# A change to a kernel

A Trainium2 kernel in Tile for eight cores. Each change is traced through the code before it is run; then its result is given, and at the end why.

## The inputs

From the reference program:

~~~python
D_MODEL = 2048
BATCH = 1
SEQ = 256
DEPTH = 2
N_MIXERS = 2
N_GDN_LAYERS = (DEPTH + 1) // 2
N_DSA_LAYERS = DEPTH // 2
GDN_QK_HEADS = 16
GDN_V_HEADS = 32
GDN_DK = 128
GDN_DV = 128
GDN_CONV = 4
GDN_CHUNK = 64
GDN_QK_W = GDN_QK_HEADS * GDN_DK
GDN_V_W = GDN_V_HEADS * GDN_DV
GDN_IN_W = 2 * GDN_QK_W + 2 * GDN_V_W + 2 * GDN_V_HEADS
DSA_HEADS = 16
DSA_KV_HEADS = 4
DSA_GROUP = DSA_HEADS // DSA_KV_HEADS
DSA_DH = 128
IDX_HEADS = 16
IDX_DIM = 128
TOPK_MAX = 256
Q_BLOCK = 128
DSA_IN_W = DSA_HEADS * DSA_DH + 2 * DSA_KV_HEADS * DSA_DH + IDX_HEADS * IDX_DIM + IDX_DIM + IDX_HEADS
N_BUCKETS = 32
MAX_DISTANCE = 128
D_FF = 5120
FFN_CONV = 3
PLE_DIM = 256
DN_ALPHA = (2.0 * DEPTH) ** 0.25
DN_BETA = (8.0 * DEPTH) ** -0.25
LN_EPS = 1e-5
RMS_EPS = 1e-6
kernel_name = "hybrid_gdn_dsa_convglu_deepnorm"
~~~

The reference program's inputs, by name, type and shape, before any split over the cores:

~~~text
x: bfloat16 [1, 256, 2048]
p: bfloat16 [2, 1, 256, 256]
gdn_w_in: bfloat16 [1, 2048, 12352]
gdn_conv_w: bfloat16 [1, 4, 8192]
gdn_a_log: bfloat16 [1, 32]
gdn_dt_bias: bfloat16 [1, 32]
gdn_norm_g: bfloat16 [1, 128]
gdn_w_o: bfloat16 [1, 4096, 2048]
dsa_w_in: bfloat16 [1, 2048, 5264]
dsa_kidx_ln_g: bfloat16 [1, 128]
dsa_kidx_ln_b: bfloat16 [1, 128]
dsa_w_o: bfloat16 [1, 2048, 2048]
rel_bias: bfloat16 [32, 16]
ln1_g: bfloat16 [2, 2048]
ln1_b: bfloat16 [2, 2048]
ffn_w_gate: bfloat16 [2, 2048, 5120]
ffn_w_up: bfloat16 [2, 2048, 5120]
ffn_conv_w: bfloat16 [2, 3, 5120]
ffn_w_down: bfloat16 [2, 5120, 2048]
ln2_g: bfloat16 [2, 2048]
ln2_b: bfloat16 [2, 2048]
ple_w_proj: bfloat16 [2, 256, 2048]
ple_w_gate: bfloat16 [2, 2048, 2048]
~~~

## The kernel

This version passes the check below. Parts that the changes do not touch are left out, as marked.

~~~python
import math
from contextlib import ExitStack
import ml_dtypes
import numpy as np
import concourse.bass as bass
from concourse import mybir
AF = mybir.ActivationFunctionType
ALU = mybir.AluOpType
AX = mybir.AxisListType
BF = mybir.dt.bfloat16
F32 = mybir.dt.float32
G8 = [list(range(8))]
ALPHA = (2.0 * 2) ** 0.25
LN_EPS = 1e-5
RMS_EPS = 1e-6
NEG = -1e30
def input_shard_spec():
    ax = ("core_a", "core_b", "hbm")
    return {
        "gdn_a_log": (None, ax),
        "gdn_dt_bias": (None, ax),
        "gdn_w_o": (None, None, ax),
# ... lines 23 to 31 left out
def _buckets():
    d = np.arange(256)
    df = np.maximum(d, 1).astype(np.float32)
    large = 16 + (np.log(df / np.float32(16)) / np.float32(math.log(8.0)) * np.float32(16)).astype(np.int32)
    return np.where(d < 16, d, np.minimum(large, 31))
def _consts():
# ... lines 38 to 41 left out
    for l in range(7):
        b = 1 << l
        same = (i[:, None] // (2 * b)) == (i[None, :] // (2 * b))
        levels.append(same & ((i[:, None] // b) % 2 == 1) & ((i[None, :] // b) % 2 == 0))
    triu = (i[:, None] <= i[None, :])
    blocks = [ident, anti] + levels + [triu]
    cb = np.concatenate([np.asarray(b, np.float32) for b in blocks], 1)
    e = np.zeros((36, 8, 128), np.float32)
    for h in range(4):
# ... lines 51 to 56 left out
    bf = ml_dtypes.bfloat16
    return cb.astype(bf), np.ascontiguousarray(ident.astype(np.float32)), e.reshape(36, -1), oh.astype(bf)
def kernel(tc, ins, outs):
    nc = tc.nc
    V, S, T, P = nc.vector, nc.scalar, nc.tensor, nc.gpsimd
# ... lines 62 to 66 left out
    held = []
    def wload(dst, src, depth=3, gate=None):
        i = nc.sync.dma_start(out=dst, in_=src)
        if gate is not None:
            held[:] = [gate] * depth
        if held:
            tc.add_manual_dep(i.ins, held.pop().ins.name, dep, reason="weight queue")
        elif len(queue) >= depth:
            tc.add_manual_dep(i.ins, queue[-depth].ins.name, dep, reason="weight queue")
        queue.append(i)
    with (
        tc.sbuf_pool(name="wts", bufs=1) as wp,
        tc.sbuf_pool(name="cst", bufs=1) as cp,
        tc.sbuf_pool(name="gth", bufs=1) as gp,
        tc.psum_pool(name="psA", bufs=5) as psA,
        tc.psum_pool(name="psB", bufs=2) as psB,
        tc.psum_pool(name="psS", bufs=1) as psS,
        tc.tile_pool(name="drm", bufs=1, space=bass.MemoryType.DRAM) as dp,
# ... lines 85 to 87 left out
    ):
        def pa(shape, dt=F32):
            return psA.tile(shape, dt, name="pa", tag="pa")
        def pb(shape=(128, 256), dt=F32):
            return psB.tile(list(shape), dt, name="pb", tag="pb")
        def pss(shape, dt=F32):
            return psS.tile(shape, dt, name="pss", tag="pss")
        def rsqrt(dst, src, eps):
            V.tensor_scalar(dst, src, eps, None, ALU.add)
            P.tensor_tensor(dst, dst, mhalf[:, 0:1].to_broadcast([128, dst.shape[1]]), ALU.pow)
        mhalf = cp.tile([128, 1], F32, name="mhalf")
        P.memset(mhalf[:], -0.5)
        ones = cp.tile([128, 1], BF, name="ones")
        V.memset(ones[:], 1.0)
        ones128 = cp.tile([128, 1], BF, name="ones128")
        V.memset(ones128[:], 1.0 / 128)
        expo = cp.tile([128, 2], F32, name="expo")
# ... lines 105 to 108 left out
        tp = tpool.__enter__()
        cb = cp.tile([128, 10, 128], BF, name="cb")
        cbd = nc.inline_tensor(cb_np, "cb_const")
        Q = nc.sync
        S.dma_start(out=cb[:, 0, :], in_=cbd[:, 0:128])
        al = cp.tile([4, 2], BF, name="al")
        P.dma_start(out=al[:, 0:1], in_=ins["gdn_a_log"].rearrange("o h -> h o"))
        P.dma_start(out=al[:, 1:2], in_=ins["gdn_dt_bias"].rearrange("o h -> h o"))
        xt = [gp.tile([128, 2048], BF, name=f"xt{t}", tag=f"gy{t}") for t in range(2)]
        for t in range(2):
            (Q if t == 0 else S).dma_start(out=xt[t][:], in_=ins["x"][0, t * 128:(t + 1) * 128, :])
        w_in = ins["gdn_w_in"][0]
        gin = [wp.tile([128, 16, 512], BF, name=f"gin{a}", tag=f"A{a}") for a in range(3)]
        def gin_load(c0, src, parts=2):
            o = c0 % 512
            v = src.rearrange("(k p) n -> p k n", p=128)
            st = 16 // parts
            for a in range(parts):
                wload(gin[c0 // 512][:, a * st:(a + 1) * st, o:o + 256], v[:, a * st:(a + 1) * st, :], depth=3)
        wab = tp.tile([128, 16, 64], BF, name="wab", tag="wab")
        Q.dma_start(out=wab[:], in_=w_in[:, 12288:12352].rearrange("(k p) n -> p k n", p=128))
        cw = tp.tile([4, 18, 128], BF, name="cw")
        wab2 = tp.tile([128, 16, 36], BF, name="wab2")
# ... lines 132 to 134 left out
        P.dma_start(out=cw[:, 2:4, :].rearrange("t j p -> t (j p)"), in_=gcw[:, bass.ds(pid * 256 + 2048, 256)])
        P.dma_start(out=cw[:, 0:2, :].rearrange("t j p -> t (j p)"), in_=gcw[:, bass.ds(pid * 256, 256)])
        P.dma_start(out=cw[:, 4:8, :].rearrange("t j p -> t (j p)"), in_=gcw[:, bass.ds(pid * 512 + 4096, 512)])
        idf = cp.tile([128, 128], F32, name="idf")
# ... lines 139 to 142 left out
        e36 = tp.tile([36, 8, 128], F32, name="e36")
        Q.dma_start(out=e36[:].rearrange("p a b -> p (a b)"), in_=nc.inline_tensor(e_np, "e_const")[:, :])
        gin_load(256, w_in[:, bass.ds(pid * 256, 256)])
        Q.dma_start(out=cb[:, 1:, :].rearrange("p a b -> p (a b)"), in_=cbd[:, 128:])
        ident, anti = cb[:, 0, :], cb[:, 1, :]
        triu = cb[:, 9, :]
        gin_load(512, w_in[:, bass.ds(pid * 512 + 4096, 256)])
        gin_load(768, w_in[:, bass.ds(pid * 512 + 4352, 256)])
        lnr = tp.tile([2, 4, 2, 128], BF, name="lnr")
        lnf = tp.tile([128, 128], BF, name="lnf")
# ... lines 153 to 155 left out
        mcol = cp.tile([128, 3], BF, name="mcol")
# ... lines 157 to 160 left out
        xo = tp.tile([128, 2, 256], BF, name="xo")
        Q.dma_start(out=xo[:], in_=ins["x"][0][:, bass.ds(pid * 256, 256)].rearrange("(t p) d -> p t d", p=128))
        gin_load(1280, w_in[:, bass.ds(pid * 512 + 8448, 256)])
        pr = cp.tile([128, 2, 2, 256], BF, name="pr")
        Q.dma_start(out=pr[:], in_=ins["p"].rearrange("l o (t q) d -> q l (o t) d", q=128))
        oh = cp.tile([32, 256], BF, name="oh")
        Q.dma_start(out=oh[:], in_=nc.inline_tensor(oh_np, "oh_const")[:, :])
        rb = cp.tile([32, 2], BF, name="rb")
        Q.dma_start(out=rb[:], in_=ins["rel_bias"][:, :])
        def split_load(dst, src, k, parts, gate=None):
            v = src.rearrange("(k p) n -> p k n", p=128)
            st = k // parts
            for a in range(parts):
                wload(dst[:, a * st:(a + 1) * st, :], v[:, a * st:(a + 1) * st, :], gate=gate)
                gate = None
        ple_w, ple_p, ffn_w, dn_w = {}, {}, {}, {}
        def load_ffn(l):
            ffn_w[l] = wp.tile([128, 16, 1280], BF, name=f"gu{l}", tag="B")
            for a in range(0, 16, 2):
                for nm, c in (("ffn_w_gate", 0), ("ffn_w_up", 640)):
                    v = ins[nm][l].rearrange("(k p) n -> p k n", p=128)
                    wload(ffn_w[l][:, a:a + 2, c:c + 640], v[:, a:a + 2, :], depth=2 if l else 3)
        def load_dn(l, gate=None):
            dn_w[l] = ap_.tile([128, 40, 256], BF, name=f"dn{l}", tag="C")
            split_load(dn_w[l][:], ins["ffn_w_down"][l], 40, 10 if l else 5, gate)
        load_ffn(0)
        ple_w[0] = wp.tile([128, 16, 256], BF, name="pw0", tag="pw0")
        split_load(ple_w[0][:], ins["ple_w_gate"][0], 16, 2)
        for l in range(2):
            ple_p[l] = wp.tile([128, 2, 256], BF, name=f"pp{l}", tag=f"pp{l}")
            wload(ple_p[l][:], ins["ple_w_proj"][l].rearrange("(k p) n -> p k n", p=128))
        wo0 = wp.tile([128, 32, 256], BF, name="wo0", tag="A0")
        split_load(wo0[:], ins["gdn_w_o"][0], 32, 4)
        xT = gp.tile([128, 16, 256], BF, name="xT", tag="ga")
        for t in range(2):
            for b in range(2):
                ps = pa([128, 8, 128], BF)
                for k in range(8):
                    T.transpose(ps[:, k, :], xt[t][:, (b * 8 + k) * 128:(b * 8 + k + 1) * 128], ident)
                eng = V.tensor_copy if b else S.copy
                eng(xT[:, b * 8:(b + 1) * 8, t * 128:(t + 1) * 128], ps[:])
        V.tensor_copy(wab2[:, :, 0:4], wab[:, :, bass.ds(pid * 4, 4)])
        V.tensor_copy(wab2[:, :, 32:36], wab[:, :, bass.ds(pid * 4 + 32, 4)])
        lnT = cp.tile([128, 4, 2, 2], F32, name="lnT")
        gbT = cp.tile([128, 4, 2, 16], BF, name="gbT")
        folds, dgs = {}, {}
        def fold(key, w, c0s, t, l, part, parts):
            n = len(c0s)
            if part == 0:
                folds[key] = cp.tile([128, n, 2], BF, name="sw", tag=f"sw{n}")
            lo, hi = n * part // parts, n * (part + 1) // parts
            ps = pa([128, hi - lo, 2])
            for i in range(lo, hi):
                for k in range(16):
                    T.matmul(ps[:, i - lo, :], lhsT=w[:, k, c0s[i]:c0s[i] + 128], rhs=gbT[:, t:t + 2, l, k], start=k == 0, stop=k == 15)
            S.copy(folds[key][:, lo:hi, :], ps[:])
        def fold_rows(key):
            sw = folds[key]
            n = sw.shape[1]
            rows_ = cp.tile([2, n, 128], BF, name=key, tag=f"fold{n}")
            for b in range(0, n, 5):
                m = min(5, n - b)
                tr = pa([2, m, 128], BF)
                for i in range(m):
                    T.transpose(tr[:, i, :], sw[:, b + i, :], ident)
                S.copy(rows_[:, b:b + m, :], tr[:])
            folds[key] = rows_
        def fold_ffn(l, part, parts):
            fold(f"fw{l}", ffn_w[l], [c * 640 + i * 128 for i in range(5) for c in range(2)], 0, l, part, parts)
        def fold_ple(l):
            fold(f"pw{l}", ple_w[l], [0, 128], 2, l, 0, 1)
        def fdiag(l):
            dg3 = cp.tile([128, 5, 3, 128], BF, name="dg3", tag="dg3")
            for i in range(5):
                for t in range(3):
                    if l == 0:
                        V.tensor_scalar(dg3[:, i, t, :], ident, cwT[:, 8 + 5 * l + i, t:t + 1], None, ALU.mult)
                    else:
                        S.activation(dg3[:, i, t, :], ident, AF.Copy, scale=cwT[:, 8 + 5 * l + i, t:t + 1])
            return dg3
        accs_ = {}
        def proj(c0, half=None):
            if half in (None, 0):
                accs_[c0] = pb()
            acc = accs_[c0]
            for k in range(0 if half in (None, 0) else 8, 8 if half == 0 else 16):
                T.matmul(acc[:], lhsT=gin[c0 // 512][:, k, c0 % 512:c0 % 512 + 128], rhs=xT[:, k, :], start=k == 0, stop=k == 15)
            return acc
        cwT = cp.tile([128, 18, 4], F32, name="cwT")
        diag = gp.tile([128, 8, 4, 128], BF, name="diag", tag="gx")
        def raw(c0):
            rp = tp.tile([128, 259], BF, name="rp", tag="rp", bufs=3)
            V.memset(rp[:, 0:3], 0.0)
            S.copy(rp[:, 3:259], accs_[c0][:])
            return rp
        def conv_silu(rp, ci, name):
            c = pa([128, 256])
            for t in range(4):
                T.matmul(c[:], lhsT=diag[:, ci, t, :], rhs=rp[:, t:t + 256], start=t == 0, stop=t == 3)
            th = tp.tile([128, 256], F32, name="th", tag="th", bufs=2)
            S.activation(th[:], c[:], AF.Tanh)
            s = tp.tile([128, 256], BF, name=name, tag="sl_" + name, bufs=2)
            V.scalar_tensor_tensor(s[:], th[:], 1.0, c[:], ALU.add, ALU.mult)
            return s
        kT = tp.tile([128, 2, 256], BF, name="kT")
        qT = tp.tile([128, 2, 256], BF, name="qT")
        def sum_rsqrt(sqs, wcol, eps):
            n = len(sqs)
            ss = pss([128, 2 * n])
            for i, sq in enumerate(sqs):
                for c in range(2):
                    T.matmul(ss[:, 2 * i + c:2 * i + c + 1], lhsT=sq[:, c * 128:(c + 1) * 128], rhs=wcol[:, 0:1], start=True, stop=True)
            r = tp.tile([128, 2 * n], F32, name="rn", tag="rn", bufs=3)
            rsqrt(r[:], ss[:], eps)
            return r
        def row_bcast(r):
            n = r.shape[1]
            rb_ = pa([128, n, 128])
            for c in range(n):
                T.matmul(rb_[:, c, :], lhsT=r[:, c:c + 1].to_broadcast([128, 128]), rhs=idf[:], start=True, stop=True)
            return rb_[:].rearrange("p a b -> p (a b)")
        def square(s):
            sq = tp.tile([128, 256], BF, name="sq", tag="sq", bufs=3)
            S.activation(sq[:], s[:], AF.Square)
            return sq
# ... lines 286 to 288 left out
        rows = tp.tile([36, 256], F32, name="rows")
        V.memset(rows[:], 0.0)
        alf = tp.tile([4, 3], F32, name="alf")
        V.tensor_copy(alf[:, 0:2], al[:])
        S.activation(alf[:, 2:3], alf[:, 0:1], AF.Exp)
        u = tp.tile([4, 256], F32, name="u")
        V.tensor_scalar(u[:], acc[0:4, :], alf[:, 1:2], None, ALU.add)
        ua = tp.tile([4, 256], F32, name="ua")
# ... lines 297 to 299 left out
        bt = tp.tile([4, 256], F32, name="bt")
# ... lines 301 to 305 left out
        one4 = tp.tile([4, 128], F32, name="one4")
# ... lines 307 to 312 left out
        ps = pss([128, 18 * 4], BF)
# ... lines 314 to 316 left out
        def diags(*cis):
            for ci in cis:
                for t in range(4):
                    V.tensor_scalar(diag[:, ci, t, :], ident, cwT[:, ci, t:t + 1], None, ALU.mult)
# ... lines 321 to 330 left out
        col = tp.tile([128, 2, 36], F32, name="col")
        ps = pss([128, 2, 36])
# ... lines 333 to 335 left out
        dtl = gp.tile([128, 2, 4, 128], F32, name="dtl", tag="gy1")
        eb1 = tp.tile([128, 4, 128], BF, name="eb1")
        glb = tp.tile([128, 4], F32, name="glb")
        dt = tp.tile([128, 2, 4, 128], BF, name="dt")
        db = tp.tile([128, 2, 4, 128], BF, name="db", tag="wab")
        dm = dt[:].rearrange("p n h c -> p (n h) c")
        lt = tp.tile([128, 2, 4, 128], BF, name="lt")
        X = [tp.tile([128, 4, 128], BF, name=f"x{n}") for n in range(2)]
        XT = [tp.tile([128, 4, 128], BF, name=f"xt{n}") for n in range(2)]
        def spread(o, n):
            ps = pa([128, 4, 128])
            for h in range(4):
                T.matmul(ps[:, h, :], lhsT=e36[:, o + h, :], rhs=rows[:, n * 128:(n + 1) * 128], start=True, stop=True)
            return ps
        def decay(n):
            gb = spread(0, n)
            for h in range(4):
                V.tensor_scalar(dtl[:, n, h, :], gb[:, h, :], col[:, n, h:h + 1], 0.0, ALU.subtract, ALU.min)
            S.activation(dt[:, n].rearrange("p h c -> p (h c)"), dtl[:, n].rearrange("p h c -> p (h c)"), AF.Exp)
            if n == 0:
                V.tensor_copy(glb[:], gb[:, :, 127])
            else:
                S.activation(eb1[:], gb[:], AF.Exp)
# ... lines 359 to 386 left out
        ekd = tp.tile([128, 4], F32, name="ekd")
        V.tensor_tensor(ekd[:], glb[:], col[:, 0, 0:4], ALU.subtract)
        S.activation(ekd[:], ekd[:], AF.Exp)
        ebeta = tp.tile([128, 4], F32, name="ebeta")
# ... lines 391 to 393 left out
        M = {}
        def cols(ap, b, odd):
            return ap.rearrange("p (a two b) -> p a two b", two=2, b=b)[:, :, odd, :]
        def stage_m(l, n):
            b = 1 << l
            ps = pa([128, 4, 64])
            for h in range(4):
                T.matmul(ps[:, h, :], lhsT=lt[:, n, h, :], rhs=cols(X[n][:, h, :], b, 0), start=True, stop=True)
            m = tp.tile([128, 4, 128], BF, name="m", tag=f"m{n}", bufs=2)
            P.memset(m[:], 0.0)
            V.tensor_tensor(cols(m[:].rearrange("p h c -> p (h c)"), b, 0), ps[:].rearrange("p h (a b) -> p (h a) b", b=b), mview(l, b), ALU.mult)
            M[n] = m
        def mview(l, b):
            return half_masks[:, l].rearrange("p h (a b) -> p (h a) b", b=b)
        half_masks = tp.tile([128, 7, 4, 64], BF, name="hm")
# ... lines 409 to 431 left out
        qb = gp.tile([128, 2, 2, 4, 128], BF, name="qb", tag="gy0")
# ... lines 433 to 435 left out
        def vp(h, half):
            proj(512 + h * 128, half)
            if half:
                vraw[h] = raw(512 + h * 128)
        def vfin(h):
            vs = conv_silu(vraw[h], 4 + h, "v")
            def fin():
                v_ps = pss([128, 2, 128], BF)
                for n in range(2):
                    T.transpose(v_ps[:, n, :], vs[:, n * 128:(n + 1) * 128], ident)
                for n in range(2):
                    V.tensor_scalar(bv[:, n, h, :], v_ps[:, n, :], col[:, n, 32 + h:33 + h], None, ALU.mult)
            return fin
        def zp(h, half):
            acc = proj(1024 + h * 128, half)
            if not zs_:
                zs_.append(tp.tile([128, 4, 256], BF, name="zs", tag="lnr"))
            zs = zs_[0]
            if half:
                th = tp.tile([128, 256], F32, name="thz", tag="th", bufs=2)
                S.activation(th[:], acc[:], AF.Tanh, scale=0.5)
                zh = tp.tile([128, 256], F32, name="zh", tag="cv", bufs=2)
                S.activation(zh[:], acc[:], AF.Copy, scale=mcf[:, 3:4])
                V.scalar_tensor_tensor(zs[:, h, :], th[:], 1.0, zh[:], ALU.add, ALU.mult)
        qd = tp.tile([128, 4, 128], BF, name="qd")
        ktok = tp.tile([128, 2, 128], BF, name="ktok")
        def fill_q1():
            r_q.append(sum_rsqrt([qq0, qq1], ones, RMS_EPS))
        def fill_q2():
            V.scalar_tensor_tensor(qT[:].rearrange("p g c -> p (g c)")[:, 0:256], sq0[:], 128.0 ** -0.5, rbq[0][:, 0:256], ALU.mult, ALU.mult)
            V.scalar_tensor_tensor(qT[:].rearrange("p g c -> p (g c)")[:, 256:512], sq1[:], 128.0 ** -0.5, rbq[0][:, 256:512], ALU.mult, ALU.mult)
# ... lines 467 to 482 left out
        mcf = cp.tile([128, 4], F32, name="mcf")
        V.tensor_copy(mcf[:, 0:3], mcol[:])
        V.tensor_scalar(mcf[:, 3:4], mcol[:, 2:3], 0.5, None, ALU.mult)
        xoT = cp.tile([128, 2, 256], F32, name="xoT", tag="xres", bufs=2)
        def fill_params():
            ps = pss([128, 16], BF)
            for t in range(4):
                for j in range(2):
                    o = (t * 2 + j) * 2
                    T.transpose(ps[:, o:o + 2], lnr[:, t, j, :], ident[0:2, 0:2])
            V.tensor_copy(lnT[:].rearrange("p a b c -> p (a b c)"), ps[:])
            ps = pss([128, 128], BF)
            T.transpose(ps[:], lnf[:], ident)
            V.tensor_copy(gbT[:].rearrange("p a b c -> p (a b c)"), ps[:])
        def fill_xo():
            ps = pss([128, 2, 2, 128], BF)
            for j in range(2):
                for t in range(2):
                    T.transpose(ps[:, j, t, :], xo[:, t, j * 128:(j + 1) * 128], ident)
            V.tensor_copy(xoT[:].rearrange("p j (t c) -> p j t c", t=2), ps[:])
# ... lines 503 to 531 left out
        og = [gp.tile([128, 8, 4, 128], BF, name=f"og{n}", tag="gx" if n == 0 else "ga") for n in range(2)]
        rec = {}
        def rec_u0():
            ub = tp.tile([128, 4, 4, 128], BF, name="ub", tag="e36")
            rec["ub"] = ub
            u_ps = pa([128, 4, 128])
            for h in range(4):
                T.matmul(u_ps[:, h, :], lhsT=XT[0][:, h, :], rhs=bv[:, 0, h, :], start=True, stop=True)
            V.tensor_tensor(ub[:, 0], u_ps[:], ekd[:].unsqueeze(2).to_broadcast([128, 4, 128]), ALU.mult)
            S.copy(ub[:, 1], u_ps[:])
        def rec_s():
            ub = rec["ub"]
            s_ps = pa([128, 4, 128])
            for h in range(4):
                T.matmul(s_ps[:, h, :], lhsT=ktok[:, h // 2, :], rhs=ub[:, 0, h, :], start=True, stop=True)
            S.copy(ub[:, 2], s_ps[:])
        def rec_r1():
            ub = rec["ub"]
            ks_ps = pa([128, 4, 128])
            for h in range(4):
                T.matmul(ks_ps[:, h, :], lhsT=kT[:, h // 2, 128:256], rhs=ub[:, 2, h, :], start=True, stop=True)
            r1 = gp.tile([128, 4, 128], F32, name="r1", tag="gy1")
            V.tensor_tensor(r1[:], ks_ps[:], ebeta[:].unsqueeze(2).to_broadcast([128, 4, 128]), ALU.mult)
            r1b = tp.tile([128, 4, 128], BF, name="r1b")
            V.tensor_tensor(r1b[:], bv[:, 1], r1[:], ALU.subtract)
            rec["r1b"] = r1b
        def rec_u1():
            ub, r1b = rec["ub"], rec["r1b"]
            u_ps = pa([128, 4, 128])
            for h in range(4):
                T.matmul(u_ps[:, h, :], lhsT=XT[1][:, h, :], rhs=r1b[:, h, :], start=True, stop=True)
            V.tensor_copy(ub[:, 3, 0:2, :], u_ps[:, 0:2, :])
            S.copy(ub[:, 3, 2:4, :], u_ps[:, 2:4, :])
        def rec_o(n):
            ub = rec["ub"]
            o_ps = pa([128, 4, 128])
            for h in range(4):
                if n == 0:
                    T.matmul(o_ps[:, h, :], lhsT=ub[:, 1, h, :], rhs=qk[:, 0, h, :], start=True, stop=True)
                else:
                    T.matmul(o_ps[:, h, :], lhsT=ub[:, 2, h, :], rhs=qd[:, h, :], start=True, stop=False)
                    T.matmul(o_ps[:, h, :], lhsT=ub[:, 3, h, :], rhs=qk[:, 1, h, :], start=False, stop=True)
            osq = tp.tile([128, 4, 128], BF, name="osq")
            S.activation(osq[:], o_ps[:], AF.Square)
            oz = tp.tile([128, 4, 128], F32, name="oz", tag="cw")
            V.tensor_tensor(oz[:], o_ps[:], zs_[0][:, :, n * 128:(n + 1) * 128], ALU.mult)
            rec["osq"], rec["oz"] = osq, oz
        def rec_n():
            ss = pss([128, 4])
            for h in range(4):
                T.matmul(ss[:, h:h + 1], lhsT=rec["osq"][:, h, :], rhs=ones128[:, 0:1], start=True, stop=True)
            rr = tp.tile([128, 4], F32, name="rn", tag="rn", bufs=3)
            rsqrt(rr[:], ss[:], RMS_EPS)
            rec["rn"] = rr
        def rec_send(cc, n):
            rr = row_bcast(rec["rn"])
            of = gp.tile([128, 512], BF, name="of", tag="of")
            V.tensor_tensor(of[:], rec["oz"][:].rearrange("p h c -> p (h c)"), rr, ALU.mult)
            inc = cc.remote_dma_broadcast_einops(og[n][:].rearrange("p r h c -> p r (h c)"), of[:],
                                                 remote_sem=cc.sems[n], repeat="R p f -> S p R f")
            cc.wait_inc(cc.sems[n], inc, acquire=[og[n][:]])
        LAG = 3
        i = 0
        with tc.collective(replica_groups=G8, shared_outs=[og[0][:], og[1][:]], sems=2) as cc:
            for st in range(7 + LAG):
                work = [(l, n) for l, n in ((st, 0), (st - LAG, 1)) if 0 <= l < 7]
                for l, n in work:
                    stage_m(l, n)
                if i < 16:
                    slot(i)
                    i += 1
                if st == 7:
                    rec_u0()
                elif st == 8:
                    rec_o(0)
                    rec_s()
                elif st == 9:
                    rec_r1()
                for l, n in work:
                    stage_x(l, n)
                if i < 16:
                    slot(i)
                    i += 1
                if st == 8:
                    rec_n()
                elif st == 9:
                    rec_send(cc, 0)
            dgs[0] = fdiag(0)
            fold_ffn(0, 0, 4)
            rec_u1()
            fold_ffn(0, 1, 4)
            rec_o(1)
            fold_ffn(0, 2, 4)
            rec_n()
            wo_acc = [None, None]
            def wo_gdn(t, k0, k1):
                if k0 == 0:
                    wo_acc[t] = pb([128, 2, 128])
                for k in range(k0, k1):
                    for j in range(2):
                        T.matmul(wo_acc[t][:, j, :], lhsT=wo0[:, k, j * 128:(j + 1) * 128], rhs=og[t][:, k // 4, k % 4, :],
                                 start=(k == 0 and j == 0), stop=(k == 31 and j == 1))
# ... lines 634 to 637 left out
        ds = {}
        def dload(t, c0, n, src, gate=None):
            v = src.rearrange("(k p) n -> p k n", p=128)
            for a in (0, 8):
                wload(t[:, a:a + 8, c0:c0 + n], v[:, a:a + 8, :], gate=gate)
                gate = None
        dsq = ds["q"] = wp.tile([128, 16, 512], BF, name="dsq", tag="A1")
        dload(dsq, 0, 256, dw[:, bass.ds(pid * 256 + 3072, 256)])
        dload(dsq, 256, 256, dw[:, bass.ds(pid * 256, 256)])
        def load_mid(gate):
            load_dn(0, gate)
            dsk = ds["k"] = wp.tile([128, 16, 400], BF, name="dsk", tag="A2")
            dso = ds["o"] = wp.tile([128, 16, 512], BF, name="dso", tag="A0")
            dload(dsk, 0, 144, dw[:, 5120:5264])
            dload(dsk, 144, 128, dw[:, bass.ds((pid // 2) * 128 + 2560, 128)])
            dload(dsk, 272, 128, dw[:, bass.ds((pid // 2) * 128 + 2048, 128)])
            dload(dso, 0, 256, ins["dsa_w_o"][0])
            dload(dso, 256, 256, ins["ple_w_gate"][1])
            ple_w[1] = dso[:, :, 256:512]
        tpool.__exit__(None, None, None)
        ap_ = stack.enter_context(tc.sbuf_pool(name="act", bufs=1))
        def hs(t):
            return slice(t * 128, (t + 1) * 128)
        def bcast(cc, sem, dst, src):
            inc = cc.remote_dma_broadcast_einops(dst, src, remote_sem=cc.sems[sem], repeat="R p f -> S p R f")
            cc.wait_inc(cc.sems[sem], inc, acquire=[dst])
        pTs = {}
        def pp_turn(l):
            pT = pTs[l] = ap_.tile([128, 2, 256], BF, name="pT", tag="pT")
            ps = pss([128, 2, 2, 128], BF)
            for k in range(2):
                for t in range(2):
                    T.transpose(ps[:, k, t, :], pr[:, l, t, k * 128:(k + 1) * 128], ident)
            S.copy(pT[:].rearrange("p k (t c) -> p k t c", t=2), ps[:])
        def pp_proj(l):
            pp = ap_.tile([128, 2, 256], F32, name="pp", tag="pp")
            ps = pss([128, 2, 256])
            for j in range(2):
                for k in range(2):
                    T.matmul(ps[:, j, :], lhsT=ple_p[l][:, k, j * 128:(j + 1) * 128], rhs=pTs[l][:, k, :], start=k == 0, stop=k == 1)
            S.activation(pp[:], ps[:], AF.Copy, scale=0.5)
            return pp
        def gcol(t, l, j):
            return lnT[:, t, j, l:l + 1]
        def new_y():
            yg = [gp.tile([128, 8, 256], BF, name=f"yg{t}", tag=f"gy{t}") for t in range(2)]
            sg = [gp.tile([128, 8, 2], F32, name=f"sg{t}", tag=f"sg{t}") for t in range(2)]
            return yg, sg, [None, None]
        def residual_send(cc, sem, t, acc, xres, tg, l, ys3):
            yg, sg, yv = ys3
            y = ap_.tile([128, 2, 128], F32, name="y", tag="y", bufs=2)
            yv[t] = y
            V.scalar_tensor_tensor(y[:], xres[:, :, hs(t)], ALPHA, acc[:], ALU.mult, ALU.add)
            ys = ap_.tile([128, 2, 128], BF, name="ys", tag="ys", bufs=2)
            V.tensor_scalar(ys[:, 0, :], y[:, 0, :], gcol(tg, l, 0), None, ALU.mult)
            V.tensor_scalar(ys[:, 1, :], y[:, 1, :], gcol(tg, l, 1), None, ALU.mult)
            bcast(cc, sem, yg[t][:], ys[:].rearrange("p j c -> p (j c)"))
            ysq = ap_.tile([128, 2, 128], BF, name="ysq", tag="ysq", bufs=2)
            S.activation(ysq[:], y[:], AF.Square)
            ybf = ap_.tile([128, 2, 128], BF, name="ybf", tag="ybf", bufs=2)
            S.copy(ybf[:], y[:])
            def stats():
                ps = pss([128, 2])
                for si, src in enumerate((ybf, ysq)):
                    for j in range(2):
                        T.matmul(ps[:, si:si + 1], lhsT=src[:, j, :], rhs=ones[:, 0:1], start=j == 0, stop=j == 1)
                stt = ap_.tile([128, 2], F32, name="stt", tag="stt", bufs=2)
                V.tensor_copy(stt[:], ps[:])
                bcast(cc, sem + 1, sg[t][:], stt[:])
            return stats
        def ln_cols(sg):
            red = ap_.tile([128, 2], F32, name="red", tag="red", bufs=2)
            V.tensor_reduce(red[:], sg[:].rearrange("p r f -> p f r"), AX.X, ALU.add)
            c4 = ap_.tile([128, 4], F32, name="c4", tag="c4", bufs=2)
            ex = ap_.tile([128, 2], F32, name="ex", tag="ex", bufs=2)
            V.tensor_scalar(c4[:, 0:1], red[:, 0:1], -1.0 / 2048, None, ALU.mult)
            V.tensor_scalar(ex[:, 0:1], red[:, 1:2], 1.0 / 2048, LN_EPS, ALU.mult, ALU.add)
            V.scalar_tensor_tensor(ex[:, 0:1], c4[:, 0:1], c4[:, 0:1], ex[:, 0:1], ALU.mult, ALU.subtract)
            V.tensor_scalar(ex[:, 1:2], ex[:, 0:1], -1.0, LN_EPS, ALU.mult, ALU.max)
            P.tensor_tensor(c4[:, 1:3], ex[:, 1:2].to_broadcast([128, 2]), expo[:], ALU.pow)
            P.tensor_tensor(c4[:, 3:4], c4[:, 0:1], c4[:, 2:3], ALU.mult)
            return c4
        def ln_rows(c4):
            ps = pss([128, 3, 128])
            T.matmul(ps[0:2, 2, :], lhsT=c4[:, 0:2], rhs=idf[:], start=True, stop=True)
            for c in range(2):
                T.matmul(ps[:, c, :], lhsT=c4[:, 2 + c:3 + c].to_broadcast([128, 128]), rhs=idf[:], start=True, stop=True)
            srow = ap_.tile([2, 128], BF, name="srow", tag="srow", bufs=2)
            S.copy(srow[:], ps[0:2, 2, :])
            bc = ap_.tile([128, 2, 128], F32, name="bc", tag="bc", bufs=2)
            S.copy(bc[:], ps[:, 0:2, :])
            return bc, srow
        def ln_scale(y, bc):
            t = ap_.tile([128, 2, 128], F32, name="lt_", tag="t1", bufs=3)
            V.tensor_tensor(t[:], y[:], bc[:, 0:1, :].to_broadcast([128, 2, 128]), ALU.mult)
            V.tensor_tensor(t[:], t[:], bc[:, 1:2, :].to_broadcast([128, 2, 128]), ALU.add)
            return t
        def ln_apply(y, bc, tg, l, dst):
            t = ln_scale(y, bc)
            for j in range(2):
                S.activation(dst[:, j, :], t[:, j, :], AF.Identity, scale=gcol(tg, l, j), bias=gcol(tg + 1, l, j))
        def ffn(l, ys3, dg3, c40, hooks):
            yg, sg, yv = ys3
            w, rows_ = ffn_w[l], folds[f"fw{l}"]
            gu = ap_.tile([128, 5, 2, 258], BF, name="gu", tag="G")
            V.memset(gu[:, :, 0, 0:2], 0.0)
            x1 = cp.tile([128, 2, 256], F32, name="x1", tag="xres", bufs=2)
            acc, ln, hst, ready, link = {}, {}, {}, [], {}
            c41 = []
            def mm(t, i):
                a = acc[t, i] = pa([128, 2, 128])
                for c in range(2):
                    for k in range(16):
                        m = T.matmul(a[:, c, :], lhsT=w[:, k, c * 640 + i * 128:c * 640 + (i + 1) * 128],
                                 rhs=yg[t][:, k // 2, (k % 2) * 128:(k % 2 + 1) * 128], start=(k == 0 and c == 0), stop=False)
                return m
            def rank(t, i):
                a, (bc, srow) = acc[t, i], ln[t]
                for c in range(2):
                    T.matmul(a[:, c, :], lhsT=rows_[:, 2 * i + c, :], rhs=srow[:], start=False, stop=c == 1)
                V.tensor_tensor(gu[:, i, :, 2 + 128 * t:130 + 128 * t], a[:], bc[:, 0:1, :].to_broadcast([128, 2, 128]), ALU.mult)
            def conv(t, i):
# ... lines 760 to 762 left out
                th = ap_.tile([128, 128], F32, name="thf", tag="thf", bufs=2)
                S.activation(th[:], c[:], AF.Tanh)
                sl = ap_.tile([128, 128], BF, name="sl", tag="sl", bufs=2)
                V.scalar_tensor_tensor(sl[:], th[:], 1.0, c[:], ALU.add, ALU.mult)
                if i % 2 == 0:
                    hst[t] = ap_.tile([128, 2, 128], BF, name="h", tag="h", bufs=4)
# ... lines 769 to 773 left out
            def flush():
                while link and ready:
                    t, a, h = ready.pop(0)
                    bcast(link["cc"], 3 * t + a, link["hg"][t][a], h)
            def down(t, i0, i1):
                if i0 == 0:
                    acc["d", t] = pb([128, 2, 128])
                d = acc["d", t]
                for i in range(i0, i1):
                    src = link["hg"][t][i // 2]
                    o = (i % 2) * 128
                    for j in range(2):
                        for r in range(8):
                            T.matmul(d[:, j, :], lhsT=dn_w[l][:, 5 * r + i, j * 128:(j + 1) * 128], rhs=src[:, r, o:o + 128],
                                     start=(i == 0 and j == 0 and r == 0), stop=(i == 4 and j == 1 and r == 7))
            def after(i):
                if i in hooks:
                    hooks[i]()
# ... lines 792 to 817 left out
            def rest():
                ga = gp.tile([128, 2, 5120], BF, name="hg", tag="ga")
# ... lines 820 to 849 left out
        def layer(l, rest, final=False):
# ... lines 851 to 855 left out
            xg = gp.tile([128, 2, 8, 256], BF, name="xg", tag="gx")
            x2 = cp.tile([128, 2, 256], F32, name="x2", tag="xres", bufs=2)
            x3 = None
            pw = ple_w[l]
            with tc.collective(replica_groups=G8, shared_outs=[yg[0][:], yg[1][:], sg[0][:], sg[1][:], xg[:, 0], xg[:, 1]], sems=6) as cc:
# ... lines 861 to 873 left out
                def pmm(t, lo, hi):
                    if lo == 0:
                        pacc[t] = pa([128, 2, 128])
                    for k in range(lo, hi):
                        for o in range(2):
                            T.matmul(pacc[t][:, o, :], lhsT=pw[:, k, o * 128:(o + 1) * 128],
                                     rhs=yg[t][:, k // 2, (k % 2) * 128:(k % 2 + 1) * 128], start=(k == 0 and o == 0), stop=False)
                def gate(t, bc, srow):
                    for o in range(2):
                        T.matmul(pacc[t][:, o, :], lhsT=rows_[:, o, :], rhs=srow[:], start=False, stop=o == 1)
                    t1 = ap_.tile([128, 2, 128], F32, name="t1p", tag="t1", bufs=3)
                    V.tensor_tensor(t1[:], pacc[t][:], bc[:, 0:1, :].to_broadcast([128, 2, 128]), ALU.mult)
                    ths[t] = t1
                    S.activation(t1[:], t1[:], AF.Tanh, scale=0.5)
                def affine(t, bc):
                    lt = ln_scale(yv[t], bc)
                    V.tensor_scalar(x2[:, 0, hs(t)], lt[:, 0, :], gcol(2, l, 0), gcol(3, l, 0), ALU.mult, ALU.add)
                    S.activation(x2[:, 1, hs(t)], lt[:, 1, :], AF.Identity, scale=gcol(2, l, 1), bias=gcol(3, l, 1))
                def out_sum(t):
                    th = ths[t]
                    V.scalar_tensor_tensor(th[:], th[:], 1.0, pp[:, :, hs(t)], ALU.add, ALU.mult)
                    xb = xbs[t] = ap_.tile([128, 2, 128], BF, name="xb", tag="xb", bufs=2)
                    V.tensor_tensor(xb[:], th[:], x2[:, :, hs(t)], ALU.add)
                    if not final:
                        bcast(cc, 4 + t, xg[:, t], xb[:].rearrange("p j c -> p (j c)"))
                        P.tensor_tensor(x3[:, :, hs(t)], th[:], x2[:, :, hs(t)], ALU.add)
                def emit(t):
                    ps = pss([128, 2, 128], BF)
                    for o in range(2):
                        T.transpose(ps[:, o, :], xbs[t][:, o, :], ident)
                    ft = ap_.tile([128, 2, 128], BF, name="ft", tag="ys", bufs=2)
                    V.tensor_copy(ft[:], ps[:])
                    bcast(cc, 4 + t, xg[:, t], ft[:].rearrange("p j c -> p (j c)"))
                    (nc.sync if t else nc.scalar).dma_start(out=out[0, hs(t), :], in_=xg[:, t].rearrange("p r f -> p (r f)"))
                if not final:
                    x3 = cp.tile([128, 2, 256], F32, name="x3", tag="xres", bufs=2)
# ... lines 910 to 926 left out
            return xg, x3
        def wo_half(cc, sem, t, w, kt, src, xres, l, ys3, mid=None):
            acc = pb([128, 2, 128])
            for k in range(kt):
                for j in range(2):
                    T.matmul(acc[:, j, :], lhsT=w[:, k, j * 128:(j + 1) * 128], rhs=src(t, k),
                             start=(k == 0 and j == 0), stop=(k == kt - 1 and j == 1))
                if mid and k == 12:
                    mid()
            return residual_send(cc, sem, t, acc, xres, 0, l, ys3)
        order.enter_context(tc.manual_schedule(engines={mybir.EngineType.DVE, mybir.EngineType.Activation, mybir.EngineType.Pool}))
        cm = ap_.tile([128, 256], F32, name="cm")
        P.memset(cm[:], 0.0)
        P.affine_select(cm[:, 128:256], cm[:, 128:256], [[-1, 128]], ALU.is_ge, NEG, base=0, channel_multiplier=1)
        ys3 = new_y()
        with tc.collective(replica_groups=G8, shared_outs=[ys3[0][0][:], ys3[0][1][:], ys3[1][0][:], ys3[1][1][:]], sems=4) as cc:
# ... lines 943 to 950 left out
            r2 = ap_.tile([2, 384], BF, name="r2")
            V.memset(r2[:, 256:384], NEG)
            V.tensor_copy(r2[:, 0:256], ps[:])
            r2d = dp.tile([2, 384], BF, name="r2d")
            nc.sync.dma_start(out=r2d[:, :], in_=r2[:])
            hk = ap_.tile([128, 2, 256], BF, name="hk")
# ... lines 957 to 963 left out
        ys3 = new_y()
        dg = gp.tile([128, 10240], BF, name="dg", tag="ga")
        ogd = [dg[:, 2048 * t:2048 * (t + 1)].rearrange("p (r f) -> p r f", r=8) for t in range(2)]
        scg = [dg[:, 4096:6144].bitcast(F32).rearrange("p (r c) -> p r c", r=8),
               dg[:, 6144:10240].bitcast(F32).rearrange("p (r c) -> p r c", r=8)]
# ... lines 969 to 971 left out
        ):
            sp = ap_
            dsq, dsk, dso = ds["q"], ds["k"], ds["o"]
            big = ap_.tile([128, 1290], F32, name="big", tag="G")
            vtok = sp.tile([128, 2, 128], BF, name="vtok")
            kiT = sp.tile([128, 256], BF, name="kiT")
            kTd = sp.tile([128, 256], BF, name="kTd")
            qTd = sp.tile([128, 2, 2, 128], BF, name="qTd")
            lg = {}
            def xk(t, k):
                return xg[:, t, k // 2, (k % 2) * 128:(k % 2 + 1) * 128]
            def project(t, mid=None, mid2=None):
# ... lines 984 to 988 left out
                wi = sp.tile([128, 2], F32, name="wi", tag="wi", bufs=2)
                V.tensor_copy(wi[:], kv[:, bass.ds(pid * 2 + 128, 2)])
                bs = sp.tile([128, 6], F32, name="bs", tag="bs", bufs=2)
                V.bn_stats(bs[:], kv[:, 0:128])
                ba = sp.tile([128, 2], F32, name="ba", tag="ba", bufs=2)
                V.bn_aggr(ba[:], bs[:])
                rsqrt(ba[:, 1:2], ba[:, 1:2], LN_EPS)
                if t == 1:
                    topk(0, 0, 1)
                kin = sp.tile([128, 128], BF, name="kin", tag="kin")
                V.tensor_scalar(kin[:], kv[:, 0:128], ba[:, 0:1], ba[:, 1:2], ALU.subtract, ALU.mult)
                S.copy(vtok[:, t, :], kv[:, 144:272])
                if mid:
                    mid()
                qi = pa([128, 2, 128])
                for h in range(2):
                    for k in range(16):
                        T.matmul(qi[:, h, :], lhsT=dsq[:, k, h * 128:(h + 1) * 128], rhs=xk(t, k), start=k == 0, stop=k == 15)
                qiT = sp.tile([128, 2, 128], BF, name="qiT", tag="qiT")
                S.copy(qiT[:], qi[:])
                kp = pb([128, 128])
                def kmm():
                    for k in range(16):
                        T.matmul(kp[:], lhsT=dsk[:, k, 272:400], rhs=xk(t, k), start=k == 0, stop=k == 15)
# ... lines 1013 to 1015 left out
                T.transpose(ps[:], kin[:], ident)
                V.tensor_scalar(kiT[:, hs(t)], ps[:], mcf[:, 0:1], mcf[:, 1:2], ALU.mult, ALU.add)
                if mid2:
                    mid2()
# ... lines 1020 to 1023 left out
                def qmm(h):
                    for k in range(16):
                        T.matmul(qp[:, h, :], lhsT=dsq[:, k, 256 + h * 128:384 + h * 128], rhs=xk(t, k), start=k == 0, stop=k == 15)
                ps2 = pa([128, 2, n])
                for h in range(2):
                    T.matmul(ps2[:, h, :], lhsT=qiT[:, h, :], rhs=kiT[:, 0:n], start=True, stop=True)
                rl = big[:, 0:2 * n].rearrange("p (h c) -> p h c", h=2)
                S.activation(rl, ps2[:], AF.Relu)
                def score():
                    sc = sp.tile([128, 256], F32, name="sc", tag="sc", bufs=2)
                    V.scalar_tensor_tensor(sc[:, 0:n], rl[:, 0, :], wi[:, 0:1], cm[:, 256 - n:256], ALU.mult, ALU.add)
                    V.scalar_tensor_tensor(sc[:, 0:n], rl[:, 1, :], wi[:, 1:2], sc[:, 0:n], ALU.mult, ALU.add)
                    bcast(cc, t, scg[t], sc[:, 0:n])
                if t == 0:
                    score()
# ... lines 1039 to 1041 left out
                S.activation(qTd[:, t], qp[:], AF.Copy, scale=128.0 ** -0.5)
                return m if t == 0 else score
            def logits(t):
                n = 128 * (t + 1)
                lg[t] = pa([128, 2, n])
                for h in range(2):
                    T.matmul(lg[t][:, h, :], lhsT=qTd[:, t, h, :], rhs=kTd[:, 0:n], start=h == 0, stop=False)
                    T.matmul(lg[t][:, h, :], lhsT=anti, rhs=hk[:, h, 256 - n:256], start=False, stop=False)
            mks = {}
            def topk(t, i0, i1):
                n = 128 * (t + 1)
                if t not in mks:
                    wk = mks[t] = sp.tile([128, 256], F32, name="wk", tag="t1", bufs=3)
                    if t == 0:
                        V.tensor_reduce(wk[:, 0:n], scg[t].rearrange("p r f -> p f r"), AX.X, ALU.add)
                    else:
                        a = scg[1][:, :, 128:256]
                        P.tensor_tensor(a[:, 0:4], a[:, 0:4], a[:, 4:8], ALU.add)
                        P.tensor_tensor(a[:, 0:2], a[:, 0:2], a[:, 2:4], ALU.add)
                        P.tensor_tensor(wk[:, 128:256], a[:, 0], a[:, 1], ALU.add)
                        V.tensor_reduce(wk[:, 0:128], scg[1][:, :, 0:128].rearrange("p r f -> p f r"), AX.X, ALU.add)
                wk = mks[t]
                for i in range(i0, i1):
                    m8 = sp.tile([128, 8], F32, name="m8", tag="m8", bufs=2)
                    V.max(m8[:], wk[:, 0:n])
                    V.match_replace(wk[:, 0:n], m8[:], wk[:, 0:n], -3e38)
                if i1 == 8:
                    mk = sp.tile([128, 256], BF, name="mk", tag="mk", bufs=2)
                    V.tensor_scalar(mk[:, 0:n], wk[:, 0:n], -2e38, NEG, ALU.is_gt, ALU.mult)
                    mks[t] = mk
            pns, pts = {}, {}
            def softmax(t, mid=None):
                n = 128 * (t + 1)
                for h in range(2):
                    T.matmul(lg[t][:, h, :], lhsT=ident, rhs=mks[t][:, 0:n], start=False, stop=h == 1)
                mx = sp.tile([128, 2], F32, name="mx", tag="mx", bufs=2)
                V.tensor_reduce(mx[:], lg[t][:], AX.X, ALU.max, negate=True)
                pe = big[:, 512:512 + 2 * n].rearrange("p (h c) -> p h c", h=2)
                sm = sp.tile([128, 2], F32, name="sm", tag="sm", bufs=2)
                for h in range(2):
                    S.activation(pe[:, h, :], lg[t][:, h, :], AF.Exp, bias=mx[:, h:h + 1], accum_out=sm[:, h:h + 1])
                if mid:
                    mid()
                V.reciprocal(sm[:], sm[:])
                pn = pns[t] = sp.tile([128, 2, 256], BF, name="pn", tag="pT")
                for h in range(2):
                    V.tensor_scalar(pn[:, h, 0:n], pe[:, h, :], sm[:, h:h + 1], None, ALU.mult)
            def turn(t):
                pt_ps = pss([128, 2, t + 1, 128], BF)
                for h in range(2):
                    for b in range(t + 1):
                        T.transpose(pt_ps[:, h, b, :], pns[t][:, h, b * 128:(b + 1) * 128], ident)
                pt = pts[t] = sp.tile([128, 2, 2, 128], BF, name="pt", tag="pt")
                V.tensor_copy(pt[:, :, 0:t + 1, :], pt_ps[:])
            def attend(t):
                oT = pa([128, 2, 128])
                for h in range(2):
                    for b in range(t + 1):
                        T.matmul(oT[:, h, :], lhsT=vtok[:, b, :], rhs=pts[t][:, h, b, :], start=b == 0, stop=b == t)
                ob = sp.tile([128, 2, 128], BF, name="ob", tag="ob", bufs=2)
                S.copy(ob[:], oT[:])
                bcast(cc, 2 + t, ogd[t], ob[:].rearrange("p h c -> p (h c)"))
            m = project(0)
            load_dn(1, m)
            score_b = project(1, lambda: topk(0, 1, 2), lambda: topk(0, 2, 8))
            logits(0)
            logits(1)
            pp_turn(1)
            fold_ffn(1, 0, 4)
            pps[1] = pp_proj(1)
            fold_ffn(1, 1, 4)
            softmax(0, score_b)
            fold_ffn(1, 2, 4)
            turn(0)
            attend(0)
            topk(1, 0, 4)
            fold_ffn(1, 3, 4)
            fold_rows("fw1")
            src = lambda t, k: ogd[t][:, k // 2, (k % 2) * 128:(k % 2 + 1) * 128]
            st0 = wo_half(cc, 4, 0, dso, 16, src, x3, 1, ys3)
            topk(1, 4, 5)
            st0()
            topk(1, 5, 7)
            topk(1, 7, 8)
            st = {}
            softmax(1, lambda: st.update(c=ln_cols(ys3[1][0])))
            def wo_b():
                st[1] = wo_half(cc, 6, 1, dso, 16, src, x3, 1, ys3)
            rest = ffn(1, ys3, dgs[1], st["c"], {-1: lambda: turn(1), 0: lambda: attend(1), 3: wo_b, 4: lambda: st[1]()})
        layer(1, rest, final=True)
~~~

## The check

Each version is built for the chip and then run in the instruction-level simulator with its race detector on. The run must end, and the outputs must be finite and agree with the reference within bounds. A version can fail by a data race, a semaphore race, a deadlock, NaN or inf, wrong values, a read of memory that it has not written, or a refusal by the build. The simulator fills memory that was never written with NaN and refuses most reads of bytes that still belong to an earlier tile. Tile gives a tile its slot at its first write; tiles of one tag take their slots in the order in which the code first writes them, while other ready work may be reordered; a deadlock over slots is found when the kernel is built.

## Change 1, to the kernel above

~~~diff
--- before.py
+++ after.py
@@ -92,6 +92,11 @@
             return psB.tile(list(shape), dt, name="pb", tag="pb")
         def pss(shape, dt=F32):
             return psS.tile(shape, dt, name="pss", tag="pss")
+        def warm(n, src=None):
+            src = cb[:, 1:5, :] if src is None else src
+            ps = pa([128, 512])
+            for _ in range(n):
+                T.matmul(ps[:], lhsT=src[:, 0, :], rhs=src.rearrange("p a b -> p (a b)"), start=True, stop=True)
         def rsqrt(dst, src, eps):
             V.tensor_scalar(dst, src, eps, None, ALU.add)
             P.tensor_tensor(dst, dst, mhalf[:, 0:1].to_broadcast([128, dst.shape[1]]), ALU.pow)
@@ -192,6 +197,9 @@
         wo0 = wp.tile([128, 32, 256], BF, name="wo0", tag="A0")
         split_load(wo0[:], ins["gdn_w_o"][0], 32, 4)
         xT = gp.tile([128, 16, 256], BF, name="xT", tag="ga")
+        zero = tp.tile([128, 4, 128], BF, name="zero", tag="cv", bufs=2)
+        V.memset(zero[:], 0.0)
+        warm(8, zero[:])
         for t in range(2):
             for b in range(2):
                 ps = pa([128, 8, 128], BF)
@@ -619,10 +627,13 @@
             dgs[0] = fdiag(0)
             fold_ffn(0, 0, 4)
             rec_u1()
+            warm(3)
             fold_ffn(0, 1, 4)
             rec_o(1)
+            warm(3)
             fold_ffn(0, 2, 4)
             rec_n()
+            warm(3)
             wo_acc = [None, None]
             def wo_gdn(t, k0, k1):
                 if k0 == 0:
@@ -1055,11 +1066,11 @@
                     if t == 0:
                         V.tensor_reduce(wk[:, 0:n], scg[t].rearrange("p r f -> p f r"), AX.X, ALU.add)
                     else:
-                        a = scg[1][:, :, 128:256]
+                        a = scg[1][:, :, 176:256]
                         P.tensor_tensor(a[:, 0:4], a[:, 0:4], a[:, 4:8], ALU.add)
                         P.tensor_tensor(a[:, 0:2], a[:, 0:2], a[:, 2:4], ALU.add)
-                        P.tensor_tensor(wk[:, 128:256], a[:, 0], a[:, 1], ALU.add)
-                        V.tensor_reduce(wk[:, 0:128], scg[1][:, :, 0:128].rearrange("p r f -> p f r"), AX.X, ALU.add)
+                        P.tensor_tensor(wk[:, 176:256], a[:, 0], a[:, 1], ALU.add)
+                        V.tensor_reduce(wk[:, 0:176], scg[1][:, :, 0:176].rearrange("p r f -> p f r"), AX.X, ALU.add)
                 wk = mks[t]
                 for i in range(i0, i1):
                     m8 = sp.tile([128, 8], F32, name="m8", tag="m8", bufs=2)
@@ -1069,19 +1080,19 @@
                     mk = sp.tile([128, 256], BF, name="mk", tag="mk", bufs=2)
                     V.tensor_scalar(mk[:, 0:n], wk[:, 0:n], -2e38, NEG, ALU.is_gt, ALU.mult)
                     mks[t] = mk
-            pns, pts = {}, {}
-            def softmax(t, mid=None):
+            pns, pts, pes = {}, {}, []
+            def softmax(t):
                 n = 128 * (t + 1)
                 for h in range(2):
                     T.matmul(lg[t][:, h, :], lhsT=ident, rhs=mks[t][:, 0:n], start=False, stop=h == 1)
                 mx = sp.tile([128, 2], F32, name="mx", tag="mx", bufs=2)
                 V.tensor_reduce(mx[:], lg[t][:], AX.X, ALU.max, negate=True)
-                pe = big[:, 512:512 + 2 * n].rearrange("p (h c) -> p h c", h=2)
+                if t == 0:
+                    pes.append(gp.tile([128, 2, 2, 256], F32, name="pes", tag="gx"))
+                pe = pes[0][:, t, :, 0:n]
                 sm = sp.tile([128, 2], F32, name="sm", tag="sm", bufs=2)
                 for h in range(2):
                     S.activation(pe[:, h, :], lg[t][:, h, :], AF.Exp, bias=mx[:, h:h + 1], accum_out=sm[:, h:h + 1])
-                if mid:
-                    mid()
                 V.reciprocal(sm[:], sm[:])
                 pn = pns[t] = sp.tile([128, 2, 256], BF, name="pn", tag="pT")
                 for h in range(2):
@@ -1103,29 +1114,39 @@
                 bcast(cc, 2 + t, ogd[t], ob[:].rearrange("p h c -> p (h c)"))
             m = project(0)
             load_dn(1, m)
-            score_b = project(1, lambda: topk(0, 1, 2), lambda: topk(0, 2, 8))
+            score_b = project(1, lambda: topk(0, 1, 2), lambda: topk(0, 2, 6))
+            score_b()
+            topk(0, 6, 8)
             logits(0)
             logits(1)
             pp_turn(1)
             fold_ffn(1, 0, 4)
             pps[1] = pp_proj(1)
             fold_ffn(1, 1, 4)
-            softmax(0, score_b)
+            warm(3)
+            softmax(0)
+            warm(2)
+            turn(0)
+            warm(2)
+            attend(0)
+            topk(1, 0, 3)
             fold_ffn(1, 2, 4)
-            turn(0)
-            attend(0)
-            topk(1, 0, 4)
+            warm(2)
             fold_ffn(1, 3, 4)
             fold_rows("fw1")
+            warm(2)
             src = lambda t, k: ogd[t][:, k // 2, (k % 2) * 128:(k % 2 + 1) * 128]
             st0 = wo_half(cc, 4, 0, dso, 16, src, x3, 1, ys3)
-            topk(1, 4, 5)
+            warm(4)
+            topk(1, 3, 4)
             st0()
-            topk(1, 5, 7)
+            topk(1, 4, 7)
+            warm(6)
+            c40 = ln_cols(ys3[1][0])
             topk(1, 7, 8)
             st = {}
-            softmax(1, lambda: st.update(c=ln_cols(ys3[1][0])))
             def wo_b():
                 st[1] = wo_half(cc, 6, 1, dso, 16, src, x3, 1, ys3)
-            rest = ffn(1, ys3, dgs[1], st["c"], {-1: lambda: turn(1), 0: lambda: attend(1), 3: wo_b, 4: lambda: st[1]()})
+            rest = ffn(1, ys3, dgs[1], c40, {-1: lambda: softmax(1), 0: lambda: turn(1), 1: lambda: attend(1), 3: wo_b,
+                                             4: lambda: st[1]()})
         layer(1, rest, final=True)
~~~

### Trace

1. The diff in order.
 - `warm(n, src)`: one `pa` tile [128,512] F32 (2048 bytes, one bank), n matmuls into it, no reader.
 - `zero`: `tp` tag "cv", bufs=2, [128,4,128] BF, memset on Vector, then `warm(8, zero[:])`.
 - Three `warm(3)` calls among `rec_u1`, `rec_o(1)` and `rec_n`.
 - `topk(1)`: the Pool/Vector column split moves from 128 to 176.
 - `softmax`: loses `mid`; `pe` moves from `big` (tag "G") to `pes`, `gp` tag "gx", [128,2,2,256] F32.
 - The driver: `score_b()` earlier, `topk` pieces re-cut, `c40` computed directly, further `warm` calls, hooks now -1 softmax, 0 turn, 1 attend.

2. `warm` operands. `cb[:, 1:5, :]` is 4*128 = 512 columns, `src[:, 0, :]` is [128,128], and the output is 512 fp32 columns: exactly one bank, within the 512-column limit in the Trainium skill's PSUM page. Both operands are bf16 in SBUF. Every matmul has start=True, so stale bits do not matter. Who writes `cb[:,1:5]`? `Q.dma_start(out=cb[:, 1:, :]...)`, far above the first call with the default source. The first call passes `zero`, and `V.memset(zero[:], 0.0)` writes all 512 columns before it. `cb` holds masks and identities, so the products are finite, and nothing reads them.

3. "cv" slots. `zero` takes 4*128*2 = 1024 bytes per partition; `zh` under the same tag and bufs takes 256*4 = 1024. The slot does not grow. `zero` has a memset and eight matmuls as its only accessors, none depending on later "cv" tiles, so it frees its slot early.

4. PSUM slots for `warm`. Could an unread `pa` tile hold its slot? Its release depends on its matmuls alone, so it ends with the nth. In the GDN phase the neighbours (`fold`, `rec_u1`, `rec_o`) copy their own tiles out on Scalar or Vector with no need of the warm tile. In the DSA phase `lg[0]` and `lg[1]` are long-lived: two of five slots, leaving three for `fold`, `warm` and `attend`. `fold_ffn(1,2,4)`'s tile is drained by `S.copy` directly after its matmuls. No wait cycle is formed there.

5. `topk(1)` split. `scg[1]` is 4096 BF columns bitcast to F32: 2048 values, r=8, c=256. `a` is [128,8,80]. Pool sums 8 to 4 to 2 to 1 and writes `wk[:, 176:256]`, 80 columns; Vector reduces 0:176 into `wk[:, 0:176]`. Together they cover 256 without overlap, and the in-place Pool writes stay in columns 176 and up, which Vector does not read. All operands are SBUF, legal for GpSimd.

6. Are the eight rounds kept? For t=0: (0,1) in `project`, (1,2), (2,6), (6,8), eight in all; `mk` is made at `i1 == 8`, before `softmax(0)`. For t=1: (0,3), (3,4), (4,7), (7,8), again eight, with `mks[1]` becoming `mk` before `ffn` is called. The first call of each t builds `wk`; `topk(1,0,3)` follows `score_b()`, whose `bcast(cc, t, scg[t], ...)` carries the acquire of `scg[1]`.

7. `score_b()` moved ahead. It reads `rl` (big columns 0:512, written by Relu inside `project(1)`), `wi` and `cm`, all written earlier. Send order on the collective remains 0, 1, 2 (attend 0), 4, 5, 3, 6, 7, and every core runs the same program, so no core waits for a send another has placed behind that same wait.

8. `pes` in "gx". The prior occupant is layer 0's `xg`: 2*8*256*2 = 8192 bytes; `pes` takes 2*2*256*4 = 4096, so it fits. Does any read of `xg` follow? `xk` is used by `project` only, for kv, qi, kp and qp, and both projections precede `softmax(0)`. The first write of `pes` waits for those readers. Could a peer still write `xg`? Each half's arrival is acquired by `wait_inc` before those reads.

9. `pes` to the end. The next "gx" tile is `xg` in `layer(1, ...)`, called after `ffn` has returned; `softmax(1)` is a hook of `ffn`, which is called inside the `with`. Its exponentials write `pes[:,1,:,0:256]` and the normalising multiply reads the same columns; t=0 uses only `pes[:,0,:,0:128]`. Nothing unwritten is read. A remote write into the new `xg` needs that collective's tile, which succeeds `pes` in the slot.

10. Why not `big`? `gu` in `ffn` shares tag "G", bufs=1, and is memset at entry, before hook -1. With `pe` in `pes`, `big`'s last access is `score_b`'s read of `rl`, before `ffn`. So the `gu` memset has no later `big` access to wait for.

11. `lg[1]` now lives into `ffn`. Suspicion: do the `mm` accumulators exhaust the five slots before `softmax(1)` drains `lg[1]`? The lines calling `after(-1)` are left out. A cycle would need five `pa` tiles first written ahead of hook -1; the index -1 precedes `mm(0,0)` by its numbering, though that is not printed. At hook 1, `attend(1)` takes one slot, beside `mm` tiles for at most the first few i, and `S.copy(ob[:], oT[:])` frees it without needing any `rank`. `lg[1]` keeps its own bank, so its start=False mask matmuls add to bits set by `logits(1)`.

12. Smaller tags. "pT": the pT of layer 1 is last read in `pp_proj(1)`, `pn` of t=0 in `turn(0)`, then `pn` of t=1 in `turn(1)`. "pt": `attend(0)` precedes `turn(1)`. `pss` in `turn(1)` is drained by a Vector copy. The chain softmax at -1, turn at 0, attend at 1, `wo_b` at 3, `st[1]()` at 4 follows the data order. That `after(1)` is reached is on left-out lines; `after` itself accepts any i.

13. `c40`. `ln_cols(ys3[1][0])` reads `sg[0]`, sent by `st0()` just above `topk(1,4,7)`. The value is handed to `ffn` directly in place of `st["c"]`; `st` itself still serves `wo_b`.

14. Weighing. No printed line gives a fault. The riskiest new access is the `pes` write over layer 0's `xg`, closed by both `project` calls preceding `softmax(0)` and by tile release on "gx". The remaining doubt is slot pressure from `lg[1]` inside the unseen part of `ffn`, which would show as a deadlock at build. The forecast is a pass.

Verdict before the run: it passes the check (chance of passing: 85 in 100).

### Result

The version passed the check.

## Why change 1 passed

A near version deadlocked:

~~~text
concourse.bass_interp.DeadlockException: Deadlock detected!
Tile gu_3363 (needed by I-3364, InstMemset from kernel.py::754) is waiting for a slot of tag 'G' of pool 'act' (bufs=1); all of that tag's slots are held by big_2712.
If the tiles on a line above must be live at the same time, raise bufs= for their tag or give some of them another tag.
Core 0, ins I-3402, InstTensorReduce from kernel.py::1089 deadlocked waiting for instruction I-3364, InstMemset from kernel.py::754 to start in instruction I-3402
Core 0, ins I-3404, InstActivation from kernel.py::1093 deadlocked waiting for instruction I-3402, InstTensorReduce from kernel.py::1089 to complete in instruction I-3404
[cut]
~~~

From that version to this one:

~~~diff
--- before.py
+++ after.py
@@ -1081,5 +1081,5 @@
                     V.tensor_scalar(mk[:, 0:n], wk[:, 0:n], -2e38, NEG, ALU.is_gt, ALU.mult)
                     mks[t] = mk
-            pns, pts = {}, {}
+            pns, pts, pes = {}, {}, []
             def softmax(t):
                 n = 128 * (t + 1)
@@ -1088,5 +1088,7 @@
                 mx = sp.tile([128, 2], F32, name="mx", tag="mx", bufs=2)
                 V.tensor_reduce(mx[:], lg[t][:], AX.X, ALU.max, negate=True)
-                pe = big[:, 512:512 + 2 * n].rearrange("p (h c) -> p h c", h=2)
+                if t == 0:
+                    pes.append(gp.tile([128, 2, 2, 256], F32, name="pes", tag="gx"))
+                pe = pes[0][:, t, :, 0:n]
                 sm = sp.tile([128, 2], F32, name="sm", tag="sm", bufs=2)
                 for h in range(2):
~~~

The change could most easily have broken at tag "G" of pool "act", which has one slot. It moves `softmax(1)` from before `ffn` to hook -1. On entry `ffn` makes `gu` under tag "G" and runs `V.memset(gu[:, :, 0, 0:2], 0.0)`, and no hook is called until later. So by then `big`, which holds that slot, must have no access left.

`pe = pes[0][:, t, :, 0:n]` ensures this: the exponentials now sit in "gx", and the last access to `big` is `score_b()` reading `rl`, before `ffn`. In "gx", the earlier `xg` is read, in the printed lines, only through `xk` in the two `project` calls, which precede `softmax(0)`; 4096 bytes per partition replace 8192.

The near version kept `pe = big[:, 512:512 + 2 * n]`. Its message closes the ring: `gu_3363`, needed by memset I-3364, waits for `big_2712`; the max reduce I-3402 waits for I-3364 to start; the exponential I-3404 waits for I-3402. That `big` is released only after the exponentials' access follows from the code. `tc.manual_schedule` names DVE, and the message shows the reduce held behind the memset, as the code orders them. The one-slot rule is in the code and the message. In the kernel before the change, `softmax(1, ...)` ran before `ffn`, which protected the same `big` slice.

On a chip. No chip run of this version is shown, and a pass in the simulator leaves that open.

The trace in hindsight. Step 10 decided it: `big` has no access after `score_b()`, so the `gu` memset has nothing later to wait for. The near run confirms that very hazard, although step 14 ranked the "gx" reuse as riskier. Step 11 rested on left-out lines of `ffn` for when hook -1 runs, and step 12 for hook 1 being reached. Step 11's guess that hook -1 precedes `mm(0,0)` is very likely false: `gu_3363` and I-3364 suggest that tiles and instructions share one count, and the 37 numbers between I-3364 and I-3402 are exactly `x1`, one `mm` tile with its 32 matmuls, the two mask matmuls and `mx`. One `mm` tile ahead of the hook takes one slot of tag "pa", so the step's conclusion stands. The pass settles step 11's doubt about a slot deadlock from `lg[1]`, for this build.

To carry over. When a stage moves into a hook of a routine, list the tiles the routine writes before that hook and check that none shares a one-slot tag with a tile the moved stage still uses.
